# Rescheduling of the adaLN modulation rows across the two layers, with more landing space for them and an issue-order hint for the next layer's first weight splits

A Trainium2 kernel in Tile, reviewed for correctness before it was run.

## The reference

~~~python
import jax, jax.numpy as jnp
from jax import lax
import numpy as np
D_MODEL = 1024
BATCH = 1
SEQ = 512
DEPTH = 2
CHUNK = 64
D_RWKV = D_MODEL // 2
HEAD_SIZE = 64
N_HEADS = D_RWKV // HEAD_SIZE
D_DECAY_LORA = max(32, int(round(1.8 * D_MODEL ** 0.5 / 32)) * 32)
D_AAA_LORA = max(32, int(round(1.8 * D_MODEL ** 0.5 / 32)) * 32)
D_MV_LORA = max(32, int(round(0.7 * D_MODEL ** 0.5 / 32)) * 32)
D_GATE_LORA = max(32, int(round(0.6 * D_MODEL ** 0.8 / 32)) * 32)
D_POOL = D_MODEL // 2
POOL_WINDOWS = (2, 4, 8, 16)
N_POOL_GROUPS = len(POOL_WINDOWS)
POOL_GROUP = D_POOL // N_POOL_GROUPS
D_FF = ((8 * D_MODEL // 3 + 255) // 256) * 256
N_SHIFT = 3 * D_RWKV + D_DECAY_LORA + D_AAA_LORA + D_GATE_LORA
N_IN = N_SHIFT + D_POOL + 2 * D_MODEL
N_MOD = 6 * D_MODEL
EPS_RMS = 1e-6
EPS_GN = 64e-5
kernel_name = "hybrid_rwkv7_multipool_adaln_trunk"
def rms_norm(x, g):
    xf = x.astype(jnp.float32)
    y = xf * lax.rsqrt(jnp.mean(xf * xf, axis=-1, keepdims=True) + EPS_RMS)
    return (y * g.astype(jnp.float32)).astype(x.dtype)
def token_shift(z, mu):
    prev = jnp.pad(z, ((0, 0), (1, 0), (0, 0)))[:, :-1]
    return z + (prev - z) * mu
def wkv7_scan(r, w, k, v, kk, a):
    B, S, H, N = r.shape
    def to_chunks(t):
        return jnp.moveaxis(t, 1, 0).reshape(S // CHUNK, CHUNK, B, H, N)
    def step(state, inp):
        r_t, w_t, k_t, v_t, kk_t, a_t = inp
        sk = jnp.einsum('bhvk,bhk->bhv', state, kk_t)
        state = (state * w_t[:, :, None, :]
                 - sk[..., None] * (a_t * kk_t)[:, :, None, :]
                 + v_t[..., None] * k_t[:, :, None, :])
        return state, jnp.einsum('bhvk,bhk->bhv', state, r_t)
    def chunk_step(state, chunk_inp):
        return lax.scan(step, state, chunk_inp)
    state0 = jnp.zeros((B, H, N, N), jnp.float32)
    _, ys = lax.scan(chunk_step, state0, tuple(to_chunks(t) for t in (r, w, k, v, kk, a)))
    return jnp.moveaxis(ys.reshape(S, B, H, N), 0, 1)
def rwkv7_time_mix(ps, vl, v_first, w0, w_up, a0, a_up, v0, v_up, g_up, k_k, k_a, r_k, lnx_g, lnx_b):
    B, S, _ = ps.shape
    dt = ps.dtype
    f32 = jnp.float32
    o = 0
    r = ps[..., o:o + D_RWKV]; o += D_RWKV
    k = ps[..., o:o + D_RWKV]; o += D_RWKV
    v = ps[..., o:o + D_RWKV]; o += D_RWKV
    wl = ps[..., o:o + D_DECAY_LORA]; o += D_DECAY_LORA
    al = ps[..., o:o + D_AAA_LORA]; o += D_AAA_LORA
    gl = ps[..., o:o + D_GATE_LORA]
    log_w = -jax.nn.softplus(-(w0 + jnp.tanh(wl) @ w_up)) - 0.5
    decay = jnp.exp(-jnp.exp(log_w.astype(f32)))
    a = jax.nn.sigmoid(a0 + al @ a_up)
    g = jax.nn.sigmoid(gl) @ g_up
    if vl is None:
        v_first = v
    else:
        v = v + (v_first - v) * jax.nn.sigmoid(v0 + vl @ v_up)
    def heads(t):
        return t.reshape(B, S, N_HEADS, HEAD_SIZE).astype(f32)
    kk = heads(k * k_k)
    kk = kk / jnp.maximum(jnp.sqrt(jnp.sum(kk * kk, axis=-1, keepdims=True)), 1e-12)
    k = k * (1 + (a - 1) * k_a)
    r_h, k_h, v_h, a_h, w_h = heads(r), heads(k), heads(v), heads(a), heads(decay)
    y = wkv7_scan(r_h, w_h, k_h, v_h, kk, a_h)
    mean = jnp.mean(y, axis=-1, keepdims=True)
    var = jnp.mean(jnp.square(y - mean), axis=-1, keepdims=True)
    y = (y - mean) * lax.rsqrt(var + EPS_GN)
    y = y.reshape(B, S, D_RWKV) * lnx_g.astype(f32) + lnx_b.astype(f32)
    bonus = jnp.sum(r_h * k_h * r_k.astype(f32), axis=-1, keepdims=True) * v_h
    y = (y + bonus.reshape(B, S, D_RWKV)) * g.astype(f32)
    return y.astype(dt), v_first
def multiscale_pool(z, pool_w, pool_scale):
    B, S, _ = z.shape
    zg = z.reshape(B, S, N_POOL_GROUPS, POOL_GROUP).astype(jnp.float32)
    cs = jnp.cumsum(zg, axis=1)
    pos = jnp.arange(1, S + 1, dtype=jnp.float32)
    means = []
    for gi, win in enumerate(POOL_WINDOWS):
        cg = cs[:, :, gi]
        lower = jnp.pad(cg, ((0, 0), (win, 0), (0, 0)))[:, :S]
        count = jnp.minimum(pos, float(win))[None, :, None]
        means.append((cg - lower) / count)
    pooled = (jnp.stack(means, axis=2) - zg).astype(z.dtype)
    y = jnp.einsum('bsgc,gcd->bsgd', pooled, pool_w)
    return y.reshape(B, S, D_POOL) * pool_scale
def setup_inputs(seed: int = 0) -> dict:
    key = jax.random.key(seed)
    ks = iter(jax.random.split(key, 32))
    f32 = jnp.float32
    def nrm(shape, s):
        return jax.random.normal(next(ks), shape, f32) * s
    def uni(shape, lo, hi):
        return jax.random.uniform(next(ks), shape, f32, lo, hi)
    L, Lv = DEPTH, DEPTH - 1
    return {
        "x": nrm((BATCH, SEQ, D_MODEL), 1.0),
        "c": nrm((BATCH, D_MODEL), 1.0),
        "ada_w": nrm((L, D_MODEL, N_MOD), 0.5 * D_MODEL ** -0.5),
        "ada_b": nrm((L, N_MOD), 0.1),
        "norm1_g": 1.0 + nrm((L, D_MODEL), 0.1),
        "w_in": nrm((L, D_MODEL, N_IN), D_MODEL ** -0.5),
        "v_down": nrm((Lv, D_MODEL, D_MV_LORA), D_MODEL ** -0.5),
        "mu_shift": uni((L, N_SHIFT), 0.0, 1.0),
        "mu_v": uni((Lv, D_MV_LORA), 0.0, 1.0),
        "w0": uni((L, D_RWKV), -6.0, -1.0),
        "w_up": nrm((L, D_DECAY_LORA, D_RWKV), 0.5 * D_DECAY_LORA ** -0.5),
        "a0": nrm((L, D_RWKV), 0.1),
        "a_up": nrm((L, D_AAA_LORA, D_RWKV), 0.5 * D_AAA_LORA ** -0.5),
        "v0": nrm((Lv, D_RWKV), 0.1),
        "v_up": nrm((Lv, D_MV_LORA, D_RWKV), 0.5 * D_MV_LORA ** -0.5),
        "g_up": nrm((L, D_GATE_LORA, D_RWKV), D_GATE_LORA ** -0.5),
        "k_k": 0.85 + nrm((L, D_RWKV), 0.05),
        "k_a": 1.0 + nrm((L, D_RWKV), 0.05),
        "r_k": nrm((L, N_HEADS, HEAD_SIZE), 0.1),
        "lnx_g": 1.0 + nrm((L, D_RWKV), 0.1),
        "lnx_b": nrm((L, D_RWKV), 0.02),
        "pool_w": nrm((L, N_POOL_GROUPS, POOL_GROUP, POOL_GROUP), POOL_GROUP ** -0.5),
        "pool_scale": 1.0 + nrm((L, D_POOL), 0.1),
        "proj_a": nrm((L, D_RWKV, D_MODEL), D_RWKV ** -0.5),
        "proj_b": nrm((L, D_POOL, D_MODEL), D_POOL ** -0.5),
        "w_out": nrm((L, D_MODEL, D_MODEL), D_MODEL ** -0.5),
        "norm2_g": 1.0 + nrm((L, D_MODEL), 0.1),
        "w_gu": nrm((L, D_MODEL, 2 * D_FF), D_MODEL ** -0.5),
        "w_down": nrm((L, D_FF, D_MODEL), D_FF ** -0.5),
        "final_g": 1.0 + nrm((D_MODEL,), 0.1),
    }
def reference(x, c, ada_w, ada_b, norm1_g, w_in, v_down, mu_shift, mu_v, w0, w_up, a0, a_up, v0, v_up,
              g_up, k_k, k_a, r_k, lnx_g, lnx_b, pool_w, pool_scale, proj_a, proj_b, w_out, norm2_g,
              w_gu, w_down, final_g):
    B, S, D = x.shape
    c_act = jax.nn.silu(c)
    v_first = None
    for l in range(DEPTH):
        mod = c_act @ ada_w[l] + ada_b[l]
        sh1, sc1, gt1, sh2, sc2, gt2 = [m[:, None, :] for m in jnp.split(mod, 6, axis=-1)]
        h = rms_norm(x, norm1_g[l]) * (1 + sc1) + sh1
        if l == 0:
            p = h @ w_in[0]
            vl = None
        else:
            p = h @ jnp.concatenate([w_in[l], v_down[l - 1]], axis=1)
            vl = token_shift(p[..., N_IN:], mu_v[l - 1])
        ps = token_shift(p[..., :N_SHIFT], mu_shift[l])
        z_pool = p[..., N_SHIFT:N_SHIFT + D_POOL]
        br_gate = jax.nn.sigmoid(p[..., N_SHIFT + D_POOL:N_IN]).reshape(B, S, 2, D)
        y_a, v_first = rwkv7_time_mix(ps, vl, v_first, w0[l], w_up[l], a0[l], a_up[l],
                                      None if l == 0 else v0[l - 1], None if l == 0 else v_up[l - 1],
                                      g_up[l], k_k[l], k_a[l], r_k[l], lnx_g[l], lnx_b[l])
        y_b = multiscale_pool(z_pool, pool_w[l], pool_scale[l])
        mixed = br_gate[:, :, 0] * (y_a @ proj_a[l]) + br_gate[:, :, 1] * (y_b @ proj_b[l])
        x = x + gt1 * (mixed @ w_out[l])
        h2 = rms_norm(x, norm2_g[l]) * (1 + sc2) + sh2
        gate, up = jnp.split(h2 @ w_gu[l], 2, axis=-1)
        x = x + gt2 * ((jax.nn.silu(gate) * up) @ w_down[l])
    return rms_norm(x, final_g)
_drawn_inputs = setup_inputs
def setup_inputs(seed=0):
    import zlib
    import numpy as np
    out = dict(_drawn_inputs(seed))
    spreads = {}
    factors = {'v_down': 2.925,
     'mu_v': 6.544,
     'w_up': 8.0,
     'a0': 8.0,
     'v0': 8.0,
     'v_up': 2.981,
     'k_k': 5.308,
     'k_a': 5.143,
     'lnx_g': 4.264,
     'lnx_b': 8.0}
    for name, (base, spread) in spreads.items():
        noise = np.random.default_rng([zlib.crc32(name.encode()), seed]).standard_normal(out[name].shape)
        drawn = base * np.exp(spread * noise) if base else spread * noise
        out[name] = __import__('jax').numpy.asarray(drawn.astype(out[name].dtype))
    for name, factor in factors.items():
        out[name] = (out[name] * factor).astype(out[name].dtype)
    return out
~~~

## The kernel before

This version passed the check below.

Parts that the change does not touch are left out, as marked.

~~~python
import itertools
import math
from contextlib import ExitStack
import numpy as np
import concourse.bacc as bacc
import concourse.bass as bass
import concourse.tile as tile
from concourse import mybir
from concourse.bass_utils import run_bass_kernel_spmd
F32 = mybir.dt.float32
F32R = mybir.dt.float32r
AF = mybir.ActivationFunctionType
ALU = mybir.AluOpType
PSUM = bass.MemoryType.PSUM
DRAM = bass.MemoryType.DRAM
P = 128
D = 1024
S = 512
L = 2
KC = D // P
FF = 2816
FC = FF // P
NJ = 4
C = 64
NC_ = S // C
N_SHIFT = 1824
N_POOL = 512
WINDOWS = (2, 4, 8, 16)
PAD = 16
DECAY = math.exp(-0.5)
EPS_RMS = 1e-6
EPS_GN = 64e-5
O_R, O_K, O_V, O_WL, O_GL = 0, 512, 1024, 1536, 1664
LORA, GL, GV, POOL0, KRV0, GATE0 = 0, 1, 2, 3, 7, 19
N_CH = 35
COLS = {}
# ... lines 37 to 48 left out
N_COLS = _layout()
PARS = [(0, slice(0, C), slice(C, P)), (1, slice(C, P), slice(0, C))]
SOME = 1
LATE = 26
NORM = ((12, 4), (14, 10))
EARLY = ((2, 5, 5, 4), (3, 6, 6, 6))
FIRST = (8, 3)
SLOT = (
    ((8, True, 1), (8, True, 1), (8, True, 1)),
    (
        (0, False, 0), (3, True, 0), (3, False, 1), (2, False, 0), (4, True, 1), (3, False, 0), (3, False, 1),
        (4, True, 1), (1, False, 0), (1, False, 0),
    ),
)
SOLVE = (51, 2)
CHAIN = (1, 2, 1, 3)
ALL = slice(0, S)
HALVES = (slice(0, S // 2), slice(S // 2, S))
AWAY = range(10, 21)
HIDDEN = [*AWAY, *(k for k in range(FC) if k not in AWAY)]
PLAIN = 3
CST = {"ident": (0, 128), "block": (128, 128), "mask": (256, 128), "reset": (384, 512), "count": (896, 64)}
N_CST = 960
def constants():
# ... lines 73 to 79 left out
    cst[:, 384:896] = (np.arange(S) % C != 0)[None, :]
    for g, w in enumerate(WINDOWS):
        cst[:, 896 + 16 * g : 912 + 16 * g] = (1.0 / np.minimum(np.arange(1, 17), w))[None, :]
    return cst
class Trunk:
    def __init__(self, ctx, tc, a, out):
        self.ctx, self.tc, self.nc, self.a, self.out = ctx, tc, tc.nc, a, out
        self.pinned, self.last, self.by_dma = False, None, False
        self.third, self.turn, self.ahead, self.on_way, self.land = None, 0, 1, [], []
        self.count, self.fetched = 0, []
        self.hf, self.exact, self.later = None, False, []
        nc = self.nc
        pool = lambda **k: ctx.enter_context(self.pool(**k))
        self.const = pool(name="const", bufs=1)
        self.wraw = pool(name="wraw", bufs=3)
# ... lines 95 to 98 left out
        self.cst = self.const.tile([P, N_CST], F32, name="cst")
        self.cols = self.const.tile([P, N_COLS], F32, name="cols")
        self.ones = self.const.tile([P, P], F32, name="ones")
        self.mean = self.const.tile([P, 1], F32, name="mean")
        self.eps = self.const.tile([P, 2], F32, name="eps")
        self.mods = [self.const.tile([P, 48], F32, name=f"mods{l}") for l in range(L)]
        self.gsc = [self.const.tile([P, 16], F32, name=f"gsc{l}") for l in range(L)]
        self.omm = [self.const.tile([P, 15], F32, name=f"omm{l}") for l in range(L)]
        self.omka = [self.const.tile([P, 4], F32, name=f"omka{l}") for l in range(L)]
        self.xs = [self.dram.tile([P, S], F32, name=f"xs{k}") for k in range(KC)]
        self.yb = {
            (n, g): self.dram.tile([P, S], F32, name=f"{n}{g}") for n in ("yh", "yl") for g in range(4)
        }
        self.vf = [self.dram.tile([P, S], F32, name=f"vf{j}") for j in range(NJ)]
        self.hd = {k: self.dram.tile([P, S], F32, name=f"hd{k}") for k in AWAY}
    def pool(self, **k):
        if "space" in k:
            return self.tc.tile_pool(**k)
        return self.tc.tile_pool(reuse_waits="tile", **k)
    def c(self, name):
        at, n = CST[name]
        return self.cst[:, at : at + n]
    def col(self, key, i, rows=slice(0, P)):
        at = COLS[key] + i
        return self.cols[rows, at : at + 1]
    def acc(self):
        return self.psum.tile([P, S], F32, tag="acc", name="acc")
    def m(self):
        return self.psum.tile([P, S], F32, tag="m", name="m")
    def fetch(self, src):
        raw = self.wraw.tile([P, 1024], F32, tag="raw", name="raw")
        self.nc.sync.dma_start(raw, src)
        return raw
    def weights(self, src, engine=None, pool=None, pair=None):
# ... lines 133 to 138 left out
                pool = self.whl if self.turn else self.third
        new = lambda n: pool.tile([P, 1024], F32R, tag=n, name=n)
        hi, lo = pair() if pair else (new("whi"), new("wlo"))
        self.on(nc.scalar, "copy")(hi, raw)
        self.count += 1
        if self.by_dma and (self.by_dma is True or self.count % self.by_dma):
            nc.scalar.activation(lo, raw, AF.Copy, scale=-1.0)
            nc.gpsimd.dma_start(lo, src, accum_op=ALU.add)
        else:
            self.on(nc.vector, "tensor_tensor")(lo, raw, hi.bitcast(F32), ALU.subtract)
        return hi, lo
    def weights_in(self, l, i, engine=None, pool=None, both=None, pair=None):
        if i != GV:
            return self.weights(self.a["w_in"][l, i], engine, pool, pair)
        nc = self.nc
        raw = self.wraw.tile([P, 1024], F32, tag="raw", name="raw")
        nc.sync.dma_start(raw, self.a["w_in"][l, i])
        if both is None:
            both = (pool or self.whl).tile([P, 1024], F32R, tag="whi", name="whi")
        cut = lambda t, at: t.rearrange("p (k n) -> p k n", n=P)[:, :, at : at + C]
        nc.scalar.copy(cut(both, 0), cut(raw, 0))
        (engine or nc.vector).tensor_tensor(cut(both, C), cut(raw, C), cut(both, 0).bitcast(F32), ALU.subtract)
        return both, None
    def mm(self, *args, transpose=False, **k):
        tensor = self.nc.tensor
        i = (tensor.transpose if transpose else tensor.matmul)(*args, **k).ins
        if self.pinned and self.last:
            order = mybir.DependencyInfo(mybir.DependencyClass.NoSync, mybir.DependencyReason.DATA)
            self.tc.add_manual_dep(i, self.last.name, order, reason="order")
        self.last = i
    def block(self, ps, w, i, hi, lo, start, stop):
        if w[1] is None:
            passes = [(ps, P, hi), (ps[0:C], C, lo)]
            for n, (o, m, x) in enumerate(passes if start else passes[::-1]):
                self.mm(o, w[0][:, i * P : i * P + m], x, start=start and n == 0, stop=stop and n == 1)
            return
        wh, wl = w[0][:, i * P : (i + 1) * P], w[1][:, i * P : (i + 1) * P]
        self.mm(ps, wh, hi, start=start, stop=False)
        self.mm(ps, wh, lo, start=False, stop=False)
        self.mm(ps, wl, hi, start=False, stop=stop)
    def on(self, engine, name):
        op = getattr(engine, name)
        return (lambda *a, **k: self.tc.keep_in_program_order(op(*a, **k))) if self.exact else op
    def split(self, hi, lo, x):
        nc = self.nc
        self.on(nc.scalar, "copy")(hi, x)
        self.on(nc.vector, "tensor_tensor")(lo, x, hi.bitcast(F32), ALU.subtract)
    def rows(self, l, i, pool=None):
        if self.land:
            raw = self.land.pop(0)
            self.land.append(raw)
        else:
            raw = (pool or self.wraw).tile([P, 1024], F32, tag="raw", name="raw")
        self.nc.sync.dma_start(raw, self.a["ada"][l, i])
        return raw
    def modulation(self, l, which, raws=None):
        nc = self.nc
        b = COLS["ada_b", l]
        for i in which:
            raw = raws[i] if raws else self.rows(l, i)
            self.on(nc.vector, "tensor_tensor_reduce")(
                out=raw, in0=raw, in1=self.cact, scale=1.0, scalar=self.cols[:, b + i : b + i + 1],
                op0=ALU.mult, op1=ALU.add, accum_out=self.mods[l][:, i : i + 1],
            )
    def some(self, n):
        for _ in range(n):
            ahead = max(1, len(self.land))
            self.flush(ahead - 1)
            while self.todo and len(self.on_way) < ahead:
                l, i = self.todo.pop(0)
                self.on_way.append((l, i, self.rows(l, i)))
    def flush(self, left=0):
        while len(self.on_way) > left:
            l, i, raw = self.on_way.pop(0)
            self.modulation(l, [i], {i: raw})
    def gains(self, l, which, lo=0, hi=KC):
        nc = self.nc
        g = COLS[("norm1_g", "norm2_g")[which], l]
# ... lines 217 to 221 left out
    def start(self):
        nc, a = self.nc, self.a
        self.cact = self.const.tile([P, D], F32, name="cact")
# ... lines 225 to 242 left out
    def soon(self, function):
        t = self.const.tile([P, 2], F32, tag="soon", name="soon")
        self.tc.keep_in_program_order(self.nc.scalar.activation(t, self.eps, function))
    def square(self, x, k, hs):
        nc = self.nc
        if k == 0:
            self.ssum = self.tmp.tile([P, S], F32, tag="ssum", name="ssum", bufs=1)
            nc.scalar.activation(self.ssum[:, hs], x[:, hs], AF.Square)
        else:
            sq = self.tmp.tile([P, S], F32, tag="sq", name="sq", bufs=2)
            nc.scalar.activation(sq[:, hs], x[:, hs], AF.Square)
            nc.vector.tensor_tensor(self.ssum[:, hs], self.ssum[:, hs], sq[:, hs], ALU.add)
    def rstd(self, hs, between=lambda: None):
# ... lines 256 to 261 left out
        r = self.tmp.tile([P, 4], F32, tag="r4", name="r4", bufs=2)
        nc.scalar.activation(r[:, 0:n], st[:, 0:n], AF.Sqrt, bias=self.eps[:, 0:1])
        nc.vector.reciprocal(r[:, 0:n], r[:, 0:n])
        dg = self.tmp.tile([P, S], F32, tag="sq", name="dg", bufs=2)
# ... lines 266 to 273 left out
    def new_h(self):
        self.h = [
            (
                self.hp.tile([P, S], F32R, tag=f"hh{k}", name="hh"),
                self.hp.tile([P, S], F32R, tag=f"hl{k}", name="hl"),
# ... lines 279 to 281 left out
    def modulated(self, l, which, x, rb, k, hs):
        nc = self.nc
        n = hs.stop - hs.start
        t = self.tmp.tile([P, S], F32, tag="nt", name="nt", bufs=2)[:, 0:n]
        nc.vector.tensor_tensor(t, x[:, hs], rb, ALU.mult)
        if self.hf is None:
            h = self.tmp.tile([P, S], F32, tag="nh", name="nh", bufs=2)[:, 0:n]
# ... lines 289 to 316 left out
    def abreast(self, items):
        ws = [self.weights(*item[0]) for item in items]
        banks = [self.acc() for _ in items]
        for k in range(KC):
            for (_, done), w, ps in zip(items, ws, banks):
# ... lines 322 to 324 left out
                yield
    def side(self, l, gate, landing):
        nc = self.nc
        self.new_h()
# ... lines 329 to 348 left out
    def go(self, stream, n=None):
        while n is None or n > 0:
            if next(stream, self) is self:
                return
            n = n and n - 1
    def outer(self, banks, ws, hs):
        for k in range(KC):
            hi, lo = (t[:, hs] for t in self.h[k])
            part = lambda w, n: w[n][:, k * P : (k + 1) * P]
            for ps, w in zip(banks, ws):
                if w[1] is None:
                    self.block(ps[:, hs], w, k, hi, lo, k == 0, k == KC - 1)
                else:
                    self.mm(ps[:, hs], part(w, 0), hi, start=k == 0, stop=False)
                    self.mm(ps[:, hs], part(w, 1), hi, start=False, stop=False)
                yield
            for ps, w in zip(banks, ws):
                if w[1] is not None:
                    self.mm(ps[:, hs], part(w, 0), lo, start=False, stop=k == KC - 1)
    def first(self, banks, ws):
        for k in range(KC):
            for ps, w in zip(banks, ws):
                self.block(ps, w, k, *self.h[k], k == 0, k == KC - 1)
    def banked(self, ws):
        return [self.acc() if i < 4 else self.m() for i in range(len(ws))]
    def onward(self, l, which, xs, soon, late, last, head=NORM[0]):
        self.new_h()
# ... lines 376 to 380 left out
        for hs, n in zip(HALVES, (head, NORM[1])):
            self.go(under, n[0])
            rb = self.rstd(hs, lambda: self.go(under, n[1]))
            self.go(under)
            for k in range(KC):
                self.modulated(l, which, xs[k], rb, k, hs)
                if banks is None:
                    ws += late()
                    banks = self.banked(ws)
            under = self.outer(banks, ws, hs)
        self.soon(AF.Silu if which else AF.Sigmoid)
        self.go(under)
        self.pinned = False
        return banks
    def shifted(self, l, ps, mu, dst):
        nc = self.nc
        if mu == GV:
            z = self.pt("z")[0:C]
            dst = dst[0:C]
            nc.scalar.copy(z, ps[C:])
            nc.vector.tensor_tensor(z, z, ps[0:C], ALU.add)
            n, x = C, z
# ... lines 403 to 409 left out
    def loras(self, l, sm, sl):
        nc = self.nc
        sub = lambda out, x, hi: nc.vector.tensor_tensor(out, x, hi.bitcast(F32), ALU.subtract)
        raw = [self.wraw.tile([P, 1024], F32, tag="raw", name="raw") for _ in range(3)]
        nc.sync.dma_start(raw[0], self.a["wa_up"][l])
        nc.sync.dma_start(raw[1][0:96, :], self.a["gv_up"][l])
        nc.sync.dma_start(raw[2][:, 0:512], self.a["g_up"][l])
        self.wa = [sl.tile([P, n], F32R, name=f"wa{n}") for n in (1024, 512)]
        nc.scalar.copy(self.wa[0], raw[0])
        for par, h, o in PARS:
            cs = slice(par * 512, (par + 1) * 512)
            sub(self.wa[1][h], raw[0][h, cs], self.wa[0][h, cs])
        self.wgv = [p.tile([96, 512], F32R, name="wgv") for p in (sm, sl)[: l + 1]]
        for i in range(l + 1):
            cs = slice(512 * i, 512 * i + 512)
            nc.scalar.copy(self.wgv[i], raw[1][0:96, cs])
            sub(self.wgv[i][64:96], raw[1][64:96, cs], self.wgv[i][64:96])
        self.wg = [sm.tile([P, 512], F32R, name=f"wg{i}") for i in range(2)]
        self.split(*self.wg, raw[2][:, 0:512])
        self.xwa = [sl.tile([P, S], F32R, name=f"xwa{i}") for i in range(2)]
        self.xgv = [p.tile([96, S], F32R, name="xgv") for p in (sm, sl)[: l + 1]]
        self.xg = [sm.tile([P, S], F32R, name=f"xg{i}") for i in range(2)]
# ... lines 432 to 445 left out
        for i in range(l + 1):
            nc.scalar.copy(self.xgv[i][q[i]], x[q[i]])
            sub(self.xgv[i][q[1 - i]], x[q[i]], self.xgv[i][q[i]])
            nc.scalar.copy(self.xgv[i][q[2]], x[q[i]])
    def gate(self, j, pool):
        nc = self.nc
        js = slice(j * P, (j + 1) * P)
        ps = self.m()
        self.mm(ps, self.wgv[0][:, js], self.xgv[0], start=True, stop=False)
        for w, x in ((0, 0), (0, 1), (1, 0)):
            self.mm(ps, self.wg[w][:, js], self.xg[x], start=False, stop=(w == 1))
        g = pool.tile([P, S], F32, tag="o", name="g", bufs=2)
        nc.scalar.copy(g, ps)
        nc.sync.dma_start(self.g[:, j, :], g)
    def ups(self, js):
        both = [self.m(), self.m()]
        for i, ps in enumerate(both):
            w = self.wa[0][:, 512 * i + js.start : 512 * i + js.stop]
            self.mm(ps, w, self.xwa[i], start=True, stop=False)
        for i, h, o in PARS:
            self.mm(both[i], self.wa[1][h, js], self.xwa[i][h], start=False, stop=True)
        return both
    def pt(self, name):
        return self.pre.tile([P, S], F32, tag="p", name=name)
    def pooled(self, l, zs, st, fill):
        nc, tc = self.nc, self.tc
        with self.pool(name="pl", bufs=1, side="right") as pl:
            pw = pl.tile([P, 512], F32, name="pw")
            nc.sync.dma_start(pw, self.a["pool_w"][l])
            for g in range(4):
                ps = zs[g]
                if l == 0:
                    self.some(SOME)
                z = pl.tile([P, PAD + S], F32, tag="z", name="z", bufs=2)
                nc.gpsimd.memset(z[:, 0:PAD], 0.0)
                nc.scalar.copy(z[:, PAD:], ps)
                s, n = z, 1
                for i in range(g + 1):
                    q = pl.tile([P, PAD + S], F32, tag="q", name="q", bufs=2)
# ... lines 485 to 488 left out
                pd = pl.tile([P, S], F32, tag="pd", name="pd", bufs=2)
                nc.vector.scalar_tensor_tensor(
                    out=pd, in0=s[:, PAD:], scalar=1.0 / n, in1=z[:, PAD:], op0=ALU.mult, op1=ALU.subtract
                )
                hd = pl.tile([P, 16], F32, tag="hd", name="hd", bufs=2)
                nc.vector.tensor_tensor(
                    hd, s[:, PAD : PAD + 16], self.c("count")[:, 16 * g : 16 * g + 16], ALU.mult
                )
                nc.vector.tensor_tensor(pd[:, 0:16], hd, z[:, PAD : PAD + 16], ALU.subtract)
                self.go(st, KC)
                self.go(fill, EARLY[l][g])
# ... lines 500 to 504 left out
                hi = pl.tile([P, S], F32R, tag="yh", name="yh", bufs=2)
                lo = pl.tile([P, S], F32R, tag="yl", name="yl", bufs=2)
                nc.scalar.activation(hi, py, AF.Copy, scale=sc)
                nc.vector.scalar_tensor_tensor(
                    out=lo, in0=py, scalar=sc, in1=hi.bitcast(F32), op0=ALU.mult, op1=ALU.subtract
                )
                for n, t in (("yh", hi), ("yl", lo)):
# ... lines 512 to 517 left out
    def front(self, l, j):
# ... lines 519 to 544 left out
        pp = pre.tile([P, NC_, C + 1], F32, tag="p", name="pp")
# ... lines 546 to 564 left out
        bk = pre.tile([P, NC_, 2, C], F32, tag="bk", name="bk", bufs=2)
# ... lines 566 to 628 left out
    def solve(self):
        nc, tc = self.nc, self.tc
        B = 32
        units = [(j, c) for j in range(NJ) for c in range(NC_)]
        with self.pool(name="sv", bufs=1, side="right") as sv:
            tmp = sv.tile([P, B, B], F32, name="tmp")
            A = sv.tile([P, B, B], F32, name="A")
            T = sv.tile([P, B, B], F32, name="T")
            tn = sv.tile([P, B, B], F32, name="tn")
# ... lines 638 to 701 left out
    def chain(self, l, sc):
# ... lines 703 to 708 left out
        for c in range(NC_):
# ... lines 710 to 716 left out
            zs = sc.tile([P, NJ * C], F32, tag="zs", name="zs", bufs=1)
# ... lines 718 to 729 left out
            if c < NC_ - 1:
# ... lines 731 to 735 left out
                hn = sc.tile([P, NJ, C], F32, tag="hn", name="hn", bufs=2)
# ... lines 737 to 766 left out
    def read(self, l, sc, c, y):
        nc = self.nc
        ts = slice(c * C, (c + 2) * C)
        b = sc.tile([P, NJ, 2 * C], F32, tag="b", name="b", bufs=2)
        nc.sync.dma_start(b, self.bv[:, :, ts])
        g = sc.tile([P, NJ, 2 * C], F32, tag="g", name="g", bufs=2)
        nc.sync.dma_start(g, self.g[:, :, ts])
        n = 2 * NJ
        st = sc.tile([P, n, 6], F32, tag="st", name="st", bufs=2)
        mv = sc.tile([P, n, 2], F32, tag="mv", name="mv", bufs=2)
# ... lines 777 to 784 left out
        yn = sc.tile([P, n, C], F32, tag="yn", name="yn", bufs=1)
        yield
        yt = self.acc().rearrange("p (j t) -> p j t", t=2 * C)
        for k in range(2):
            for i in range(NJ * k, NJ * k + NJ):
                nc.vector.tensor_scalar(
                    yn[:, i, :], y8[:, i, :], mv[:, i, 0:1], mv[:, i, 1:2], ALU.subtract, ALU.mult
                )
            yield
# ... lines 794 to 806 left out
        hi, lo = self.ya[0][:, :, ts], self.ya[1][:, :, ts]
        nc.scalar.copy(hi, b)
        nc.vector.tensor_tensor(lo, b, hi.bitcast(F32), ALU.subtract)
    def mixer(self, l):
        nc, tc = self.nc, self.tc
        right = ExitStack()
        low = ExitStack()
        deep = ExitStack()
        self.third = deep.enter_context(self.pool(name="third", bufs=1, side="right"))
        self.turn = 2 * l
        self.todo, self.later = self.todo + self.later, []
        self.pre = right.enter_context(self.pool(name="pre", bufs=13, side="right"))
        sl = right.enter_context(self.pool(name="sl", bufs=1, side="right"))
        sm = low.enter_context(self.pool(name="sm", bufs=1, side="right"))
        zs = [self.early.pop(g) for g in range(POOL0, KRV0) if g in self.early]
        rest = range(POOL0 + len(zs), KRV0)
        st = self.stream([((self.a["w_in"][l, g],), zs.append) for g in rest], [self.m] * 4)
        self.go(st, KC)
        self.g = self.dram.tile([P, NJ, S], F32, tag="g", name="gd")
        self.krv = {}
        def krv(j, i):
            def done(ps):
# ... lines 829 to 834 left out
        fill = self.stream([krv(j, i) for j in range(NJ) for i in range(3)], [self.m][l:])
        self.ahead = 2 - l
        self.go(fill, FIRST[l])
        self.loras(l, sm, sl)
        self.pooled(l, zs, st, fill)
        st, self.by_dma, self.ahead = fill, True, 2
        low.close()
        gate = {}
        with ExitStack() as ctx:
            fresh = self.pt
            def gated(i, m):
                def done(ps):
                    g = fresh("g")
                    nc.scalar.activation(g, ps, AF.Sigmoid)
                    d = self.dram.tile([P, S], F32, tag=f"g{i}{m}", name="gd")
# ... lines 850 to 853 left out
            gates = itertools.chain(
                self.stream(items[:-2]), self.abreast(items[-2:]), self.side(l, gate, lambda n: fresh(n))
            )
            rw = ctx.enter_context(self.pool(name="rw", bufs=1))
            self.kr = rw.tile([P, NJ, NC_, P], F32, name="kr")
            self.ar = rw.tile([P, NJ, 2, NC_, P], F32, name="ar")
            self.bt = rw.tile([P, NJ, 2, NC_, C], F32, name="bt")
            self.vt = rw.tile([P, NJ, NC_, 2, C], F32, name="vt")
            self.pc = rw.tile([P, NJ, NC_], F32, name="pc")
            self.bv = self.dram.tile([P, NJ, S], F32, tag="bv", name="bvd")
            self.half = {}
            spare = [self.ar[:, NJ - 1, 0, :, :], self.ar[:, NJ - 1, 1, :, :]]
            self.land = [t.rearrange("p c t -> p (c t)") for t in spare]
            for j in range(NJ + 1):
                self.by_dma = 2 if j in (2, 3) else True
                if l and j == 2:
                    self.turn, self.count = self.turn + 1, 1
                if j == NJ:
                    self.flush()
                    self.land = []
                steps = [(self.front(l, j) if j < NJ else iter(()), True), (self.back(l, j - 1) if j else iter(()), False)]
                steps = {ahead: g for g, ahead in steps}
                fill = st if j < NJ - 1 else gates
                for n, ahead, some in SLOT[min(j, 1)]:
                    next(steps[ahead], None)
                    self.go(fill, n)
                    if some and (l == 0 or j):
                        self.some(1)
            right.close()
            gp = ctx.enter_context(self.pool(name="gp", bufs=1))
            fresh = lambda name: gp.tile([P, S], F32, tag=name, name=name, bufs=2)
            self.tt = gp.tile([P, NJ * NC_, C], F32, name="tt")
# ... lines 886 to 889 left out
            for _ in solve:
                self.go(gates, SOLVE[1])
            yap = right.enter_context(self.pool(name="ya", bufs=1, side="right"))
            self.ya = [yap.tile([P, NJ, S], F32R, name=n) for n in ("yah", "yal")]
            with self.pool(name="ch", bufs=1) as sc:
                for step in self.chain(l, sc):
                    self.go(gates, CHAIN[step])
            self.pinned = False
            proj = [self.weights(self.a["proj_a"][l, 0])]
            self.go(gates)
        ya = [(self.ya[0][:, j, :], self.ya[1][:, j, :]) for j in range(NJ)]
        self.xp = self.left.enter_context(self.pool(name="xp", bufs=1))
        self.tmp = self.left.enter_context(self.pool(name="t2", bufs=1))
        self.some(len(self.todo) - 8)
        self.flush()
        self.gains(l, 1)
        with ExitStack() as ctx:
            mx = ctx.enter_context(self.pool(name="mx", bufs=1))
            mixed, outs = [], []
            wout = lambda m, pool=None: self.weights(self.a["w_out"][l, m], None, pool)
            with self.pool(name="mg", bufs=3) as mg:
                for m in range(KC):
                    while len(proj) < min(4, m // 2 + 3):
                        proj.append(self.weights(self.a["proj_a"][l, len(proj)]))
                    if m == 5:
                        self.third = None
                    if m in (5, 7):
                        outs.append(wout(len(outs)))
                    w = proj[m // 2]
                    ps = self.acc()
                    for k in range(4):
                        self.block(ps, w, 4 * (m % 2) + k, *ya[k], k == 0, k == 3)
                    g0 = mg.tile([P, S], F32, tag="g0", name="g0")
# ... lines 923 to 925 left out
                    hi = mx.tile([P, S], F32R, name=f"mh{m}")
                    lo = mx.tile([P, S], F32R, name=f"ml{m}")
                    self.split(hi, lo, g0)
                    mixed.append((hi, lo))
            right.close()
            deep.close()
            self.soon(AF.Sqrt)
            self.by_dma, self.ahead = False, 1
            self.wide = ExitStack()
            hb = self.wide.enter_context(self.pool(name="hb", bufs=1, side="right"))
            self.hb = self.wide.enter_context(self.pool(name="hc", bufs=1, side="right"))
            self.hf = [p.tile([P, KC // 2, S], F32, name=n) for p, n in ((self.hb, "hf0"), (hb, "hf1"))]
            wo = ctx.enter_context(self.pool(name="wo", bufs=3))
            wk = ctx.enter_context(self.pool(name="wk", bufs=4))
            def product(m, w, hs):
                ps = self.acc() if hs.start == 0 else self.m()
# ... lines 942 to 947 left out
            for m in range(KC):
                x = self.xp.tile([P, S], F32, tag=f"x{m}", name="x")
                nc.sync.dma_start(x, self.a["x"][m] if l == 0 else self.xs[m])
                self.x.append(x)
            self.land = [self.hf[0][:, 2 * i : 2 * i + 2, :].rearrange("p k n -> p (k n)") for i in range(2)]
            for m in range(5):
                if m == len(outs):
                    outs.append(wout(m))
                self.some(1)
                self.go(product(m, outs[m], ALL))
            self.flush()
            self.land = []
            w = [wout(m, wo) for m in range(5, KC)]
            def soon():
                ws = [self.a["w_gu"][l, 2 * HIDDEN[i // 2] + i % 2] for i in range(2 * PLAIN)]
                first = [self.weights(w, None, wk) for w in ws[:4]]
                self.by_dma = True
                self.more = [self.weights(w) for w in ws[4:]]
                self.by_dma = False
                return first
            self.banks = self.onward(
# ... lines 969 to 973 left out
    def sums_of_h(self, pool, x):
        nc = self.nc
        half = KC // 2
        hf = self.hf
        b11, b12, b21, b22 = (t[:, :, hs] for t in hf for hs in HALVES)
        t = {i: tuple(pool.tile([P, half, S // 2], F32R, name=f"t{n}{i}") for n in "hl") for i in (1, 3, 2)}
        def less(tag, u, v):
            o = x(tag).rearrange("p (k n) -> p k n", k=half)
            nc.vector.tensor_tensor(o, u, v, ALU.subtract)
            return o
        one = less("x24", b12, b11)
# ... lines 985 to 995 left out
    def factors(self, l, m, f, pool, x):
# ... lines 997 to 1003 left out
        tiles = lambda tag, n, bufs: tuple(
            pool.tile([P, n], F32R, tag=f"{tag}{p}", name=f"{tag}{p}", bufs=bufs) for p in "hl"
# ... lines 1006 to 1012 left out
        whl = lambda: tuple(self.whl.tile([P, D], F32R, tag=t, name=t) for t in ("whi", "wlo"))
# ... lines 1014 to 1044 left out
    def seven(self, f, t, s, out, pool, at):
# ... lines 1046 to 1059 left out
        p = pool.tile([P, 3 * n], F32, tag="p", name="p", bufs=1)
        q = self.tmp.tile([P, S], F32, tag="nh", name="q", bufs=2)
# ... lines 1062 to 1094 left out
    def mlp(self, l):
        nc, tc = self.nc, self.tc
        right, left = self.wide, ExitStack()
        mr = right.enter_context(self.pool(name="mr", bufs=1, side="right"))
        few = FC - len(AWAY) - KC
        slots = [(mr.tile([P, few, S], F32, name="hd"), few), *((t, KC // 2) for t in self.hf)]
        slots = [t[:, k, :] for t, n in slots for k in range(n)]
        kept = dict(zip([*HIDDEN[len(AWAY) :], *AWAY], slots + slots))
        fp = right.enter_context(self.pool(name="fp", bufs=2, side="right"))
        rows = [fp.tile([P, D], F32, name=f"row{i}", bufs=1) for i in range(2)]
        pairs, ws = [], {}
        x = lambda tag: fp.tile(
            [P, S if tag == "x22" else D], F32, tag=tag, name=tag, bufs=1 if tag == "x13" else 2
        )
        def room(k):
            new = lambda tag, n, bufs: fp.tile([P, n], F32R, tag=tag, name="f", bufs=bufs)
# ... lines 1111 to 1125 left out
        def halve(n):
            for _ in range(n):
                k = len(pairs)
                pairs.append(hid[k] if k < len(hid) else room(k))
                self.split(*pairs[k], kept[k])
        hid = []
        order = [*range(FC - 2), FC - 1, FC - 2]
        def ready(c):
            if c not in ws:
                spare = lambda: [fp.tile([P, D], F32R, tag=f"row{i}", name="wr", bufs=1) for i in range(2)]
                ws[c] = self.weights(
                    self.a["w_down"][l, c], None, t3 if c == FC - 1 else None, spare if c == FC - 2 else None
                )
        with ExitStack() as ctx:
            tp = ctx.enter_context(self.pool(name="tp", bufs=1, side="right"))
            self.land = rows
            fs, steps = {}, {}
# ... lines 1143 to 1148 left out
            def begin(m):
                s = self.tmp.tile([P, S], F32, tag="sq", name="s", bufs=2)
# ... lines 1151 to 1164 left out
            banks = []
            for w in self.more:
                banks.append(self.m())
                for k in range(KC):
# ... lines 1169 to 1175 left out
            for i, m in [*enumerate(HIDDEN)][PLAIN:]:
                s, out = begin(m)
                def at(place):
                    if i == FC - 2 and place == 3:
                        self.fetched.append(self.fetch(self.a["w_down"][l, 0]))
                    if i == FC - 1:
                        if place == 0:
                            self.fetched.append(self.fetch(self.a["w_down"][l, 1]))
# ... lines 1184 to 1192 left out
                        if made:
                            nc.gpsimd.dma_start(*made)
                    elif place == 2:
                        if i % 3 == 0 and i < FC - 3:
                            self.some(1)
                        step(i + 1)
                    elif place == 3:
# ... lines 1200 to 1209 left out
            for _ in tail:
                pass
        self.hf = None
        self.soon(AF.Sqrt)
        self.exact = False
        dn = right.enter_context(self.pool(name="dn", bufs=1, side="right"))
        new = lambda n, k: dn.tile([P, S], F32R, name=f"f{n}{k}")
        self.new_h()
        while len(pairs) < 10:
            halve(1)
        hid += pairs + [[new(n, k) for n in "hl"] for k in range(len(pairs), FC - KC)] + self.h
        ready(1)
        kept[AWAY[-1]] = fp.tile([P, 3 * S // 2], F32, tag="p", name="hd", bufs=1)[:, 0:S]
        for k in AWAY:
            nc.sync.dma_start(kept[k], self.hd[k])
        t3 = right.enter_context(self.pool(name="t3", bufs=1, side="right"))
        if self.todo:
            self.land = rows
        def product(m, hs):
            ps = self.acc() if hs.start == 0 else self.m()
            ks = [*range(FC - KC, FC), *range(FC - KC)] if m == KC - 1 else range(FC)
            for i, k in enumerate(ks):
                n = m * FC + k
                while m == 0 and len(pairs) < min(FC, k + 4):
                    halve(1)
                ready(n // 8)
                if n % 8 == 0:
                    at = order.index(n // 8) + 1
                    if at < FC:
                        ready(order[at])
                self.block(ps[:, hs], ws[n // 8], n % 8, *(t[:, hs] for t in hid[k]), i == 0, i == FC - 1)
                if i == FC - 1:
                    self.behind = self.residual(m, ps, l, 1, self.x[m], hs)
                    if l < L - 1:
                        nc.sync.dma_start(self.xs[m][:, hs], self.x[m][:, hs])
                yield
        for m in range(KC - 1):
            stream = product(m, ALL)
            for n in range(6):
                self.go(stream, 3)
                if m and n % 2:
                    with tc.issue_after(self.behind.ins):
                        self.some(1)
            self.go(stream)
        self.exact = False
        if l < L - 1:
            self.some(len(self.todo) - LATE)
        self.flush()
        self.land = []
        self.later, self.todo = self.todo, []
        if l < L - 1:
            self.gains(l + 1, 0)
            pair = self.hb.tile([P, 2, D], F32R, tag="hf0", name="wn", bufs=1)
            both = mr.tile([P, few * S], F32R, tag="hd", name="wn", bufs=1)
            ahead = [
                self.weights_in(l + 1, 2, both=both[:, 0:D]),
                self.weights_in(l + 1, 3, pair=lambda: [pair[:, i, :] for i in range(2)]),
            ]
            banks = self.onward(
                l + 1, 0, self.x,
                lambda: [self.weights_in(l + 1, i) for i in range(2)],
                lambda: ahead,
                lambda hs: product(KC - 1, hs),
                (8, 4),
            )
            self.early = dict(enumerate(banks))
            right.close()
            left.close()
        else:
            self.go(product(KC - 1, HALVES[0]))
            under = product(KC - 1, HALVES[1])
            self.pinned = True
# ... lines 1282 to 1286 left out
            for hs, rb in zip(HALVES, rbs):
                for k in range(KC):
# ... lines 1289 to 1293 left out
                    (nc.scalar if k % 2 else nc.sync).dma_start(self.out[k][:, hs], x)
            right.close()
            left.close()
    def run(self):
        nc, tc = self.nc, self.tc
        with self.pool(name="t1", bufs=1) as self.tmp, self.pool(name="w0", bufs=7) as w0:
            xin = []
            for k in range(KC):
                x = w0.tile([P, S], F32, name=f"xi{k}", bufs=1)
# ... lines 1303 to 1308 left out
            for k in range(KC):
                raws[KC + k] = self.rows(0, KC + k, w0)
                raws[k] = self.rows(0, k, w0)
                if k < KRV0:
                    ws.append(self.weights_in(0, k, nc.gpsimd, w0))
# ... lines 1314 to 1396 left out
def build(nc, arrays):
    aps = {
        n: nc.dram_tensor(f"in_{n}", v.shape, F32, kind="ExternalInput").ap() for n, v in arrays.items()
    }
    out = nc.dram_tensor("out_y", (KC, P, S), F32, kind="ExternalOutput").ap()
# ... lines 1402 to 1411 left out
~~~

## The change

The change moves most of layer 1's modulation work out of the layer 1 mixer and into layer 0's MLP, leaving twelve rows instead of twenty-six. Those twelve are joined to the queue only at the `w_out` products of the layer 1 mixer, and the second norm's gains are computed after them. To keep more row loads in flight during the down projection, the slot of `hf1` is used again as two extra landing rows, and `some` drains or refills one row at a time with a floor `keep`. The first weight splits of the layer 1 mixer are queued behind the middle of the preceding normalisation, so that they do not delay it.

~~~diff
--- before.py
+++ after.py
@@ -48,9 +48,9 @@
     return at + 8
 N_COLS = _layout()
 PARS = [(0, slice(0, C), slice(C, P)), (1, slice(C, P), slice(0, C))]
 SOME = 1
-LATE = 26
+LATE = 12
 NORM = ((12, 4), (14, 10))
 EARLY = ((2, 5, 5, 4), (3, 6, 6, 6))
 FIRST = (8, 3)
 SLOT = (
@@ -86,9 +86,10 @@
         self.ctx, self.tc, self.nc, self.a, self.out = ctx, tc, tc.nc, a, out
         self.pinned, self.last, self.by_dma = False, None, False
         self.third, self.turn, self.ahead, self.on_way, self.land = None, 0, 1, [], []
         self.count, self.fetched = 0, []
-        self.hf, self.exact, self.later = None, False, []
+        self.hf, self.exact, self.later, self.keep = None, False, [], 0
+        self.after = None
         nc = self.nc
         pool = lambda **k: ctx.enter_context(self.pool(**k))
         self.const = pool(name="const", bufs=1)
         self.wraw = pool(name="wraw", bufs=3)
@@ -138,8 +139,13 @@
                 self.turn = (self.turn + 1) % 3
                 pool = self.whl if self.turn else self.third
         new = lambda n: pool.tile([P, 1024], F32R, tag=n, name=n)
         hi, lo = pair() if pair else (new("whi"), new("wlo"))
+        if self.after:
+            with self.tc.issue_after(self.after.ins):
+                nc.scalar.copy(hi, raw)
+                nc.vector.tensor_tensor(lo, raw, hi.bitcast(F32), ALU.subtract)
+            return hi, lo
         self.on(nc.scalar, "copy")(hi, raw)
         self.count += 1
         if self.by_dma and (self.by_dma is True or self.count % self.by_dma):
             nc.scalar.activation(lo, raw, AF.Copy, scale=-1.0)
@@ -202,10 +208,11 @@
             )
     def some(self, n):
         for _ in range(n):
             ahead = max(1, len(self.land))
-            self.flush(ahead - 1)
-            while self.todo and len(self.on_way) < ahead:
+            if len(self.on_way) >= ahead or len(self.todo) <= self.keep:
+                self.flush(max(0, len(self.on_way) - 1))
+            while len(self.todo) > self.keep and len(self.on_way) < ahead:
                 l, i = self.todo.pop(0)
                 self.on_way.append((l, i, self.rows(l, i)))
     def flush(self, left=0):
         while len(self.on_way) > left:
@@ -383,15 +390,18 @@
             rb = self.rstd(hs, lambda: self.go(under, n[1]))
             self.go(under)
             for k in range(KC):
                 self.modulated(l, which, xs[k], rb, k, hs)
+                if k == 4:
+                    middle = self.behind
                 if banks is None:
                     ws += late()
                     banks = self.banked(ws)
             under = self.outer(banks, ws, hs)
         self.soon(AF.Silu if which else AF.Sigmoid)
         self.go(under)
         self.pinned = False
+        self.middle = middle
         return banks
     def shifted(self, l, ps, mu, dst):
         nc = self.nc
         if mu == GV:
@@ -473,10 +483,9 @@
             pw = pl.tile([P, 512], F32, name="pw")
             nc.sync.dma_start(pw, self.a["pool_w"][l])
             for g in range(4):
                 ps = zs[g]
-                if l == 0:
-                    self.some(SOME)
+                self.some(SOME)
                 z = pl.tile([P, PAD + S], F32, tag="z", name="z", bufs=2)
                 nc.gpsimd.memset(z[:, 0:PAD], 0.0)
                 nc.scalar.copy(z[:, PAD:], ps)
                 s, n = z, 1
@@ -813,16 +822,16 @@
         low = ExitStack()
         deep = ExitStack()
         self.third = deep.enter_context(self.pool(name="third", bufs=1, side="right"))
         self.turn = 2 * l
-        self.todo, self.later = self.todo + self.later, []
         self.pre = right.enter_context(self.pool(name="pre", bufs=13, side="right"))
         sl = right.enter_context(self.pool(name="sl", bufs=1, side="right"))
         sm = low.enter_context(self.pool(name="sm", bufs=1, side="right"))
         zs = [self.early.pop(g) for g in range(POOL0, KRV0) if g in self.early]
         rest = range(POOL0 + len(zs), KRV0)
         st = self.stream([((self.a["w_in"][l, g],), zs.append) for g in rest], [self.m] * 4)
         self.go(st, KC)
+        self.after = None
         self.g = self.dram.tile([P, NJ, S], F32, tag="g", name="gd")
         self.krv = {}
         def krv(j, i):
             def done(ps):
@@ -876,9 +885,9 @@
                 fill = st if j < NJ - 1 else gates
                 for n, ahead, some in SLOT[min(j, 1)]:
                     next(steps[ahead], None)
                     self.go(fill, n)
-                    if some and (l == 0 or j):
+                    if some:
                         self.some(1)
             right.close()
             gp = ctx.enter_context(self.pool(name="gp", bufs=1))
             fresh = lambda name: gp.tile([P, S], F32, tag=name, name=name, bufs=2)
@@ -901,9 +910,8 @@
         self.xp = self.left.enter_context(self.pool(name="xp", bufs=1))
         self.tmp = self.left.enter_context(self.pool(name="t2", bufs=1))
         self.some(len(self.todo) - 8)
         self.flush()
-        self.gains(l, 1)
         with ExitStack() as ctx:
             mx = ctx.enter_context(self.pool(name="mx", bufs=1))
             mixed, outs = [], []
             wout = lambda m, pool=None: self.weights(self.a["w_out"][l, m], None, pool)
@@ -932,10 +940,11 @@
             self.soon(AF.Sqrt)
             self.by_dma, self.ahead = False, 1
             self.wide = ExitStack()
             hb = self.wide.enter_context(self.pool(name="hb", bufs=1, side="right"))
-            self.hb = self.wide.enter_context(self.pool(name="hc", bufs=1, side="right"))
-            self.hf = [p.tile([P, KC // 2, S], F32, name=n) for p, n in ((self.hb, "hf0"), (hb, "hf1"))]
+            hc = self.wide.enter_context(self.pool(name="hc", bufs=1, side="right"))
+            self.hb = hc, hb
+            self.hf = [p.tile([P, KC // 2, S], F32, name=f"hf{i}") for i, p in enumerate(self.hb)]
             wo = ctx.enter_context(self.pool(name="wo", bufs=3))
             wk = ctx.enter_context(self.pool(name="wk", bufs=4))
             def product(m, w, hs):
                 ps = self.acc() if hs.start == 0 else self.m()
@@ -948,15 +957,17 @@
             for m in range(KC):
                 x = self.xp.tile([P, S], F32, tag=f"x{m}", name="x")
                 nc.sync.dma_start(x, self.a["x"][m] if l == 0 else self.xs[m])
                 self.x.append(x)
+            self.todo += self.later
             self.land = [self.hf[0][:, 2 * i : 2 * i + 2, :].rearrange("p k n -> p (k n)") for i in range(2)]
             for m in range(5):
                 if m == len(outs):
                     outs.append(wout(m))
                 self.some(1)
                 self.go(product(m, outs[m], ALL))
             self.flush()
+            self.gains(l, 1)
             self.land = []
             w = [wout(m, wo) for m in range(5, KC)]
             def soon():
                 ws = [self.a["w_gu"][l, 2 * HIDDEN[i // 2] + i % 2] for i in range(2 * PLAIN)]
@@ -1102,8 +1113,9 @@
         kept = dict(zip([*HIDDEN[len(AWAY) :], *AWAY], slots + slots))
         fp = right.enter_context(self.pool(name="fp", bufs=2, side="right"))
         rows = [fp.tile([P, D], F32, name=f"row{i}", bufs=1) for i in range(2)]
         pairs, ws = [], {}
+        self.keep = LATE if l < L - 1 else 0
         x = lambda tag: fp.tile(
             [P, S if tag == "x22" else D], F32, tag=tag, name=tag, bufs=1 if tag == "x13" else 2
         )
         def room(k):
@@ -1192,9 +1204,9 @@
                         next(tail, None)
                         if made:
                             nc.gpsimd.dma_start(*made)
                     elif place == 2:
-                        if i % 3 == 0 and i < FC - 3:
+                        if (i + l) % (2 + l) == 0 and i < FC - 3:
                             self.some(1)
                         step(i + 1)
                     elif place == 3:
                         step(i + 1)
@@ -1222,10 +1234,9 @@
         kept[AWAY[-1]] = fp.tile([P, 3 * S // 2], F32, tag="p", name="hd", bufs=1)[:, 0:S]
         for k in AWAY:
             nc.sync.dma_start(kept[k], self.hd[k])
         t3 = right.enter_context(self.pool(name="t3", bufs=1, side="right"))
-        if self.todo:
-            self.land = rows
+        self.land = rows
         def product(m, hs):
             ps = self.acc() if hs.start == 0 else self.m()
             ks = [*range(FC - KC, FC), *range(FC - KC)] if m == KC - 1 else range(FC)
             for i, k in enumerate(ks):
@@ -1243,24 +1254,27 @@
                     if l < L - 1:
                         nc.sync.dma_start(self.xs[m][:, hs], self.x[m][:, hs])
                 yield
         for m in range(KC - 1):
+            if m == 1:
+                more = self.hb[1].tile([P, 2, D], F32, tag="hf1", name="rows", bufs=1)
+                self.land = [more[:, 0, :], more[:, 1, :], *self.land]
             stream = product(m, ALL)
             for n in range(6):
                 self.go(stream, 3)
-                if m and n % 2:
+                if n and (m or n > 4):
                     with tc.issue_after(self.behind.ins):
                         self.some(1)
             self.go(stream)
         self.exact = False
         if l < L - 1:
             self.some(len(self.todo) - LATE)
         self.flush()
-        self.land = []
+        self.land, self.keep = [], 0
         self.later, self.todo = self.todo, []
         if l < L - 1:
             self.gains(l + 1, 0)
-            pair = self.hb.tile([P, 2, D], F32R, tag="hf0", name="wn", bufs=1)
+            pair = self.hb[0].tile([P, 2, D], F32R, tag="hf0", name="wn", bufs=1)
             both = mr.tile([P, few * S], F32R, tag="hd", name="wn", bufs=1)
             ahead = [
                 self.weights_in(l + 1, 2, both=both[:, 0:D]),
                 self.weights_in(l + 1, 3, pair=lambda: [pair[:, i, :] for i in range(2)]),
@@ -1274,8 +1288,9 @@
             )
             self.early = dict(enumerate(banks))
             right.close()
             left.close()
+            self.after = self.middle
         else:
             self.go(product(KC - 1, HALVES[0]))
             under = product(KC - 1, HALVES[1])
             self.pinned = True
~~~

## The check

The check is the build for the chip, then a run in the instruction-level simulator with its race detector on. The run must end, and the outputs must be finite and agree with the reference within bounds. The ways it can end:

A. it passes
B. a data race: two accesses to the same memory (SBUF, PSUM or DRAM) that nothing orders, a PSUM bank conflict among them
C. a semaphore race: a wait that different increments can meet, or an increment or clear that is not ordered with a wait and can change what the wait sees
D. deadlock or hang: instructions wait on each other for ever, whether the build finds the cycle, the simulator stops, or the run times out
E. NaN or inf turns up in an output or on the way
F. wrong values: finite, but they differ from the reference by more than the check allows
G. a read of memory that was never written or still holds another tile's data, or an access out of bounds
H. the build refuses the kernel: no space, an operand or instruction that the hardware rules do not allow, or a check of the builder such as low-precision accumulation
I. the chip stops the program with an error

## The review, before the run

**Row bookkeeping, the main risk of wrong values.** A column of `mods` must be reduced before `gains`, `modulated` or `residual` reads it.
- Layer 0 mixer: `some` acts as before whenever `len(on_way) <= ahead` and rows remain. It still leaves 8 rows before the products. Five calls with two landing rows fetch 2+1+1+1+1 = 6, so 2 are left.
- Layer 0 MLP: assuming the unseen code appends layer 1's 48 rows before it, there are 50. The eight even `i` from 4 to 18 fetch 9, leaving 41. The down projection makes 1 + 6·5 = 31 calls, more than enough to reach `keep` = 12. The last calls drain, and `self.some(len(self.todo) - LATE)` and `self.flush()` close the rest.
- Layer 1 then has its first 36 columns. In natural order these are sh1, sc1, gt1, sh2 and four of sc2.
- Layer 1 mixer: `todo` is empty, so the now unconditional `some` calls do nothing and `some(-8)` is an empty range. `self.todo += self.later` gives 12. Six are fetched and flushed, which are the last four of sc2 and two of gt2. `self.gains(l, 1)` now stands after that flush, so sc2 is complete.
- Layer 1 MLP: six rows of gt2 remain. Calls at i = 5, 8, 11, 14, 17 fetch all six and reduce four. The other two drain at m=0 and m=1 at the latest. They serve m=6 and m=7.
- `later` is not cleared in the mixer, but the end of `mlp` overwrites it.

The column order is in unseen code. The old version ran `gains(l, 1)` with eight rows left, which fits gt2 being last.

**Reuse of `hf1`.** `more` is [P, 2, 1024] F32, the size of `hf1` ([P, 4, 512]), with the same pool and tag.
- The readers of `hf1` are the `halve` splits of blocks 17, 18, 19 and 21; block 20 was moved to the `p` tile.
- `while m == 0 and len(pairs) < min(FC, k + 4)` reaches 22 pairs at k=18, so every reader precedes the m=1 allocation.
- `hf0` already follows this pattern with `pair`.

**Rotation of landing rows.** At m=1 the list becomes `[more0, more1, rowA, rowB]`, with rowA and rowB holding the two oldest pending rows. Two fetches fill the new rows. The next call has four pending, flushes rowA and refills it. No row is overwritten with its reduction still untraced. `land` is emptied only after `flush`. The `row0`/`row1` tags are taken again by `spare` at m=7, after that flush.

**Unwritten tile.** In layer 1 `todo` is empty before m=1, so `more` is created but never written. A slot is given at first write, so it should take nothing. No earlier code shown does this.

**`self.behind`.** It is now read in `onward` and at m=0, n=5, before the MLP's own residual sets it. It must come from unseen code. Sampling it at `k == 4` right after `modulated` suggests that `modulated` sets it. If nothing did, tracing would stop.

**Order edges and deadlock.** `issue_after` only makes later instructions on one engine follow an earlier one. Both `self.after` and `self.behind` precede their dependants in program order, so the edges alone close no cycle. Only the first splits of `st` run with `after` set, then `self.after = None`.

**The early return in `weights`.** It issues the same copy and subtract. It skips `count += 1`, but layer 1 resets `count` at j=2 before the integer `by_dma` uses it.

**Other checks.**
- - `self.hb` becomes a tuple: `enumerate(self.hb)` walks it and the two other visible uses index it. `hc` still holds `hf0` and `hb` still holds `hf1`.
- PSUM banks, matmul start/stop flags and the pinned order are untouched.
- No arithmetic or dtype changes, so the error stays as before.
- Each row load and its reduction go through Tile-tracked tiles, so the semaphores are generated. The Trainium skill's DMA page says only the full completion count proves that data landed, and no hand-written wait replaces it here.

**Least trusted place.** The `more` tile at m=1: a slot taken over late in a pool opened early, and left unwritten in layer 1. The unseen source of `self.behind` is next.

A 81%, B 2%, C 1%, D 6%, E 1%, F 4%, G 2%, H 3%, I 0%.

Forecast: A.

## The result

The version passed the check. It also gave the right result on a Trainium2 chip.

## An earlier try

An earlier version of this change gave wrong values:

~~~text
output 0 (1, 512, 1024): relative error 2.251e-01 (under 2e-2 is asked for); farthest at (0, 127, 285): 1.4466147422790527 for 3.86788010597229
~~~

From that version to this one:

~~~diff
--- before.py
+++ after.py
@@ -1229,20 +1229,19 @@
         self.new_h()
         while len(pairs) < 10:
             halve(1)
         hid += pairs + [[new(n, k) for n in "hl"] for k in range(len(pairs), FC - KC)] + self.h
         ready(1)
         kept[AWAY[-1]] = fp.tile([P, 3 * S // 2], F32, tag="p", name="hd", bufs=1)[:, 0:S]
         for k in AWAY:
             nc.sync.dma_start(kept[k], self.hd[k])
         t3 = right.enter_context(self.pool(name="t3", bufs=1, side="right"))
-        more = self.hb[1].tile([P, 2, D], F32, tag="hf1", name="rows", bufs=1)
-        self.land = rows + [more[:, i, :] for i in range(2)]
+        self.land = rows
         def product(m, hs):
             ps = self.acc() if hs.start == 0 else self.m()
             ks = [*range(FC - KC, FC), *range(FC - KC)] if m == KC - 1 else range(FC)
             for i, k in enumerate(ks):
                 n = m * FC + k
                 while m == 0 and len(pairs) < min(FC, k + 4):
                     halve(1)
                 ready(n // 8)
                 if n % 8 == 0:
@@ -1250,18 +1249,21 @@
                     if at < FC:
                         ready(order[at])
                 self.block(ps[:, hs], ws[n // 8], n % 8, *(t[:, hs] for t in hid[k]), i == 0, i == FC - 1)
                 if i == FC - 1:
                     self.behind = self.residual(m, ps, l, 1, self.x[m], hs)
                     if l < L - 1:
                         nc.sync.dma_start(self.xs[m][:, hs], self.x[m][:, hs])
                 yield
         for m in range(KC - 1):
+            if m == 1:
+                more = self.hb[1].tile([P, 2, D], F32, tag="hf1", name="rows", bufs=1)
+                self.land = [more[:, 0, :], more[:, 1, :], *self.land]
             stream = product(m, ALL)
             for n in range(6):
                 self.go(stream, 3)
                 if n and (m or n > 4):
                     with tc.issue_after(self.behind.ins):
                         self.some(1)
             self.go(stream)
         self.exact = False
         if l < L - 1:
~~~

## Which parts matter

Each of these was run through the same check:

- the change without its part at lines 1106 to 1247 (from `x = lambda tag: fp.tile(`) of the kernel before: passed the check

## Why

**Landing rows.** A row load and its reduction are traced apart: `rows` writes `land.pop(0)`, and `modulation` reads that tile some calls later. Tile orders conflicting accesses in the order in which the code issues them. It cannot know that a load was issued over a row whose reduction had not been traced, so the list order must prevent that.

In layer 0's MLP, `ahead` is 2, and each `some` ends with two rows pending. No line shown drains them before the down projection. `self.land = rows` is the list that `rows` rotates in place, so its head is the oldest pending row. At m=0, n=5, `len(self.on_way) >= ahead` holds, one row is reduced, and its tile is refilled. At m=1 the list becomes `[more[:, 0, :], more[:, 1, :], *self.land]`. Two loads fill the new rows, and the next call reduces the oldest row before refilling it.

The earlier try had `rows + [more[:, i, :] for i in range(2)]` before the product loop. At m=0, n=5 `ahead` was then 4 and two rows were pending. No reduction came first, and the two loads went to the head of the list, over both pending rows. By that count:
- the two old columns were reduced from the new data;
- `out=raw` multiplied those tiles in place;
- the two new columns were then reduced from data already multiplied once.

Four finite, wrong columns fit the printed relative error of 2.251e-01. The repair changed both the place and the list order. No run separates them.

**The `hf1` slot.** The slot's last readers are splits made by `halve`. `while m == 0 and len(pairs) < min(FC, k + 4)` reaches 22 pairs at k=18. The call at m=0, n=5 comes after k=17, when 21 pairs exist. A `more` placed first in the list at m=0 would therefore have its first write issued before the split of block 21 is; not run. At m=1 every split has been issued.

**A small slip nearby.** If the MLP rotated a copy of `rows` and `self.land = rows` then restored the original, nine loads would leave the oldest pending row second. The m=0 refill would land on an unreduced row. This count takes 50 queued rows, which depends on lines left out; not run.

**Gains in layer 1.** With `LATE = 12`, the queue holds the last four columns of sc2 and all of gt2, if the columns run in natural order. Five calls with two landing rows load six of them, and `self.flush()` stands before `self.gains(l, 1)`. At its old place, `gains` would read columns of `mods` never written, which the simulator holds as NaN; not run.

**Floor and drain.** `keep` stops the loads at 12. Later calls reduce one row each, and `self.flush()` empties the rest before `land` and `keep` are reset.

**Order edges.** `issue_after` places splits behind an earlier instruction, and `self.after = None` ends it after `self.go(st, KC)`. The build and run ended, so these edges closed no cycle.

**The left-out part.** By the hunk headers, the part at lines 1106 to 1247 holds the `keep = LATE` line, the denser MLP test, the unconditional `self.land = rows` and the `more` block. The kernel passed without it. The other changes stand alone; that run does not test the list order.

**Not settled.** The initial queue, the setting of `self.behind` in `onward` and the column order are in lines left out, and such lines could also drain `on_way` or reset `land` before the down projection. The pass shows only that together they work.

## On a chip

This version also gave the right result on a Trainium2 chip, so for that run nothing about its values stays open. A simulator pass alone would leave real DMA timing open; the Trainium skill's page on DMA bandwidth and descriptors says that only the full completion count proves that data landed, and the code leaves those waits to Tile. Nothing shown tells whether the new schedule is faster.

## The review in hindsight

The forecast was right. The step that decided it was the rotation count: at m=1 the two new rows stand first, two loads fill them, and the next call "flushes rowA and refills it". The same count applied to the earlier try finds the loads going over pending rows, so the check was the right one.

The place trusted least was the right neighbourhood: the earlier try failed at the code that makes `more` and joins it to the list. The worry was stated as a slot taken over late and left unwritten in layer 1. The earlier try points rather to the list order, a wrong-values risk that was given 4%.

One real flaw, without effect: "The readers of `hf1` are the `halve` splits of blocks 17, 18, 19 and 21" leaves out blocks 7, 8 and 9. The `kept` zip puts them in the same slots first, and `while len(pairs) < 10` has them split before the product loop. The review also relied on the rotated order of `self.land` at m=1 without saying that `self.land = rows` shares one list object, which is what keeps that order.

## What to carry to other kernels

When a ring of landing buffers grows while loads are pending, list which buffers hold data whose reader has not yet been issued, and check that no load is issued into one of them before that reader, and that the old readers of each new buffer have been issued. Tracked dependencies follow issue order, so a load issued over a pending buffer can give finite wrong values rather than a race report, as the count for the earlier try indicates. When producers are moved later in a queue, recount what has been reduced at each consumer and move the consumer behind the drain.
